# A change to a kernel

A Trainium2 kernel in raw Bass. Each change is traced through the code before it is run; then its result is given, and at the end why.

## The inputs

From the reference program:

~~~python
D_MODEL = 1024
BATCH = 1
SEQ = 512
DEPTH = 1
GRID_W = 64
CTX_LEN = 256
H_RET = 4
RET_DK = 128
RET_DV = 128
RET_W = H_RET * RET_DV
H_GDN = 4
GDN_DK = 128
GDN_DV = 128
GDN_W = H_GDN * GDN_DV
SHORT_CONV = 3
CHUNK = 128
ROPE_BASE = 10000.0
N_STATE = 2 * RET_W + 2 * GDN_W + 4 * H_GDN
N_QUERY = 2 * RET_W + 2 * GDN_W + 2 * D_MODEL
N_IN = N_STATE + N_QUERY
N_EXPERTS = 64
TOP_K = 8
N_GROUPS = 8
TOPK_GROUPS = 4
D_EXPERT = 256
D_SHARED = 256
ROUTED_SCALE = 2.5
EXPERT_BLOCK = 128
EPS = 1e-6
D_MIX = D_MODEL
CONV_CH = D_MIX // 2
CONV_WIDTH = 31
N_HEADS = 8
HEAD_DIM = (D_MIX - CONV_CH) // N_HEADS
ATTN_W = N_HEADS * HEAD_DIM
NA_ROWS = 8
NA_COLS = 16
QB_W = 16
KB_W = 32
N_EXPERTS_2 = 16
D_EXPERT_2 = 2048
EC_FACTOR = 2
N_MOD = 6
NEG_INF = -1e30
W_IN_COLS = 2 * CONV_CH + 3 * ATTN_W
_drawn_inputs = setup_inputs
def setup_inputs(seed=0):
    out = dict(first_inputs(seed))
    for name, value in second_inputs(seed + 1).items():
        if name != "x":
            out[name + "_2"] = value
    return out
def setup_inputs(seed=0):
    import zlib
    import numpy as np
    out = dict(_drawn_inputs(seed))
    spreads = {}
    factors = {'norm_mix_post': 3.65,
     'norm_ffn_post': 5.486,
     'ret_gn_w': 4.362,
     'gdn_norm_w': 4.1,
     'ctx_2': 3.268,
     'b_mod_2': 4.5,
     'norm_mix_g_2': 8.0,
     'conv_b_2': 8.0,
     'conv_ln_g_2': 8.0,
     'conv_ln_b_2': 8.0,
     'rpb_2': 8.0,
     'norm_ffn_g_2': 8.0}
    for name, (base, spread) in spreads.items():
        noise = np.random.default_rng([zlib.crc32(name.encode()), seed]).standard_normal(out[name].shape)
        drawn = base * np.exp(spread * noise) if base else spread * noise
        out[name] = jnp.asarray(drawn.astype(out[name].dtype))
    for name, factor in factors.items():
        out[name] = (out[name] * factor).astype(out[name].dtype)
    return out
~~~

## The kernel

This version passes the check below. Parts that the changes do not touch are left out, as marked.

~~~python
from contextlib import ExitStack
import concourse.bass as bass
import numpy as np
from concourse import mybir
ALU = mybir.AluOpType
ACT = mybir.ActivationFunctionType
F32 = mybir.dt.float32
I32 = mybir.dt.int32
U32 = mybir.dt.uint32
AX = mybir.AxisListType.X
EPS = 1e-6
NX, NC = 4, 2
NT = NX + NC
def mask_tables():
# ... lines 15 to 17 left out
    t["ident"] = (r == c)
# ... lines 19 to 23 left out
    for n, s in enumerate((1, 2, 4, 8, 16, 32, 64)):
        same = (r // (2 * s)) == (c // (2 * s))
# ... lines 26 to 29 left out
    t["row1"] = np.broadcast_to(c + 1, (128, 128))
    t["row128"] = np.broadcast_to(128 - c, (128, 128))
    t["selx"] = np.broadcast_to(r % 32 == 0, (128, 128))
    t["selc"] = np.broadcast_to(r % 32 == 1, (128, 128))
    t["kidx"] = np.concatenate([np.repeat(127 - r, 4, 1), np.repeat(r, 4, 1)], 1)
    t["iota"] = np.broadcast_to(np.arange(160), (128, 160))
    t["by64"] = np.broadcast_to(64 * np.arange(8), (128, 8))
    t["below"] = np.broadcast_to(np.where(r >= 64, 0.0, -1.0), (128, 1))
    t["odd"] = 2 * (r + 128 * np.arange(4)[None, :]) + 1
    g = np.arange(8)
    t["gless"] = np.broadcast_to((g[None, :] < g[:, None]).reshape(1, 64), (128, 64))
# ... lines 41 to 50 left out
    cols, at = {}, 0
# ... lines 52 to 57 left out
class Signal:
    def __init__(self, sem, unit):
        self.sem, self.unit, self.n, self.table, self.total = sem, unit, 0, {}, None
    def up(self, *step):
        self.n += self.unit
        assert self.total is None or self.n <= self.table[step], (step, self.n)
        if self.total is None:
            self.table[step] = self.n
        return self.sem, self.unit
    def at(self, *step):
        return self.sem, self.table[step] if self.total is not None else 0
    def now(self):
        return self.sem, self.n
    def end(self):
        return self.sem, self.total
class Signals:
# ... lines 74 to 79 left out
    def dma(self, name):
        return self(name, 16)
# ... lines 82 to 89 left out
        self.arena, self.at, self.hi = arena, lo, hi
# ... lines 91 to 95 left out
def per_row(ap, n, m):
    return ap.rearrange("p (n o) -> p n o", o=1).broadcast_to([128, n, m])
def per_col(ap, n):
    return ap.rearrange("p (o m) -> p o m", o=1).broadcast_to([128, n, ap.shape[1]])
def heads(ap):
    return ap.rearrange("p (h n) -> p h n", h=4)
def hs(h):
    return slice(h * 128, (h + 1) * 128)
class Kernel:
    W = 53100
    def __init__(self, nc, ctx, I, out):
        self.nc, self.I, self.out = nc, I, out
        self.S = Signals(nc, ctx)
        self.arena = ctx.enter_context(nc.sbuf_tensor("arena", [128, self.W], F32))
# ... lines 110 to 112 left out
        self.C = {k: self.CT[:, a:a + n] for k, (a, n) in CCOLS.items()}
        self.ident = self.C["ident"]
        self.C["iota64"] = self.C["iota"][:, 0:64]
        self.X0 = cst.at
        self.X = cst(4096).rearrange("p (t d) -> p t d", t=4)
        self.R0 = cst.at
        self.G1, self.A2, self.S2, self.G2 = cst(1024), cst(1024), cst(1024), cst(1024)
        self.msb = cst(1536).rearrange("p (b n) -> p b n", b=3)
        self.small, self.small_at = cst(1024), 0
        self.base1 = cst.at
        ar = self.area(self.base1)
        self.HT = ar(8 * 768).rearrange("p (k n) -> p k n", k=8)
        self.keep1 = ar.at
# ... lines 126 to 132 stand in the diff
        self.ovd = dram("ovd", [65, 1], I32)
        self.slotd = dram("slotd", [128, 130], I32)
    def area(self, lo, hi=None):
        return Area(self.arena, lo, hi or self.W)
    def tiny(self, n):
        self.small_at += n
        assert self.small_at <= 1024
        return self.small[:, self.small_at - n:self.small_at]
class Norm:
    def __init__(self, K, name, tiles, bufs, trash, ssc, dstT, banks):
        self.K, self.name, self.tiles, self.bufs, self.trash = K, name, tiles, bufs, trash
        self.ssc, self.dstT, self.banks = ssc, dstT, banks
        S = K.S
        self.mm, self.dve, self.act, self.pool = S("norm_mm"), S("norm_dve"), S("norm_act"), S("norm_pool")
    def bank(self, i, half):
        return self.K.ps[self.banks[(2 * i + half) % len(self.banks)]]
    def square(self, e, i):
        n, r = self.name, self.ssc[:, i:i + 1]
        e.wait_ge(*self.act.now())
        e.activation(self.trash, self.tiles[i][0], ACT.Square, accum_out=r).then_inc(*self.act.up(n, "sq", i))
# ... lines 153 to 156 left out
        src, A, _, _ = self.tiles[i]
# ... lines 158 to 167 left out
    def transpose(self, e, i):
        n, nb, N = self.name, len(self.bufs), len(self.banks)
        e.wait_ge(*self.pool.at(n, i))
        for half in range(2):
            before = 2 * i + half - N
            if before >= 0:
                e.wait_ge(*(self.dve if before % 2 else self.act).at(n, "out", before // 2))
            for q in range(4):
                x = e.transpose(self.bank(i, half)[:, hs(q)], self.bufs[i % nb][:, hs(half * 4 + q)], self.K.ident)
            x.then_inc(*self.mm.up(n, i, half))
# ... lines 178 to 208 left out
class Rows:
    def __init__(self, K, name, rows, gains, banks):
        self.K, self.name, self.rows, self.gains, self.banks = K, name, rows, gains, banks
        S = K.S
        self.mm, self.dve, self.act = S("rows_mm"), S("rows_dve"), S("rows_act")
    def spread(self, e, n):
        N = len(self.banks)
        _, j, sel, _, _ = self.rows[n]
# ... lines 217 to 226 left out
        dst, _, _, gain, _ = self.rows[n]
# ... lines 228 to 233 left out
        dst, _, _, gain, plus = self.rows[n]
# ... lines 235 to 241 left out
    def done(self, e):
        for n, row in enumerate(self.rows):
            last = all((r[3] is None) != (row[3] is None) for r in self.rows[n + 1:])
            if last:
                e.wait_ge(*(self.act if row[3] is None else self.dve).at(self.name, n, 1))
def first_rows(K):
    S, C, I, ps, msb = K.S, K.C, K.I, K.ps, K.msb
    ar = K.area(K.keep1)
# ... lines 250 to 252 left out
    ring = [ar(6144) for _ in range(3)]
    ss = K.tiny(6)
    piece = lambda k: ring[k // 3][:, (k % 3) * 2048:(k % 3 + 1) * 2048]
    came_w = [S.dma(f"modw{k}") for k in range(8)]
    came_c, came_c2, came_b, came_const = S.dma("cvec"), S.dma("cvec2"), S.dma("modb"), S.dma("consts")
    came_gain, came_x, came_cx = S.dma("gains"), S.dma("x"), S.dma("cx")
    mm, dve, act_ = S("first_mm"), S("first_dve"), S("first_act")
    rows = Rows(K, "first", [(S1c, 0, "selc", None, 0.0), (A1c, 1, "selc", 0, 1.0),
                             (S1x, 0, "selx", None, 0.0), (A1x, 1, "selx", 0, 1.0)], gains, range(3, 8))
    hb = [ring[0][:, i * 1024:(i + 1) * 1024] for i in range(3)]
    norm = Norm(K, "mix1", [(K.X[:, i, :], A1x, S1x, i * 128) if i < 4 else (cx[:, i - 4, :], A1c, S1c, i * 128)
                            for i in range(6)], hb, ring[1][:, 0:1024], ss, K.HT, range(8))
    K.norm1 = norm
# ... lines 266 to 323 left out
def projections(K):
    S, C, I, ps, HT = K.S, K.C, K.I, K.ps, K.HT
    ar = K.area(K.keep1)
    K.FM = FM = ar(12 * 772).rearrange("p (b n) -> p b n", b=12)
    K.RK = RK = ar(3072).rearrange("p (t n) -> p t n", t=6)
    K.RV = RV = ar(3072).rearrange("p (t n) -> p t n", t=6)
    K.RQ = RQ = ar(2048).rearrange("p (t n) -> p t n", t=4)
    K.GAB = GAB = ar(96).rearrange("p (t n) -> p t n", t=6)
    K.keep2 = ar.at
# ... lines 333 to 337 left out
    K.lg, K.alog, K.dtb = lgs[:, 0:8], lgs[:, 8:16], lgs[:, 16:24]
    came_w = [S.dma("win0"), S.dma("win1")]
    came_ab, came_cw, came_lg = S.dma("wab"), S.dma("convw"), S.dma("decays")
    mm, dve, act_, pool_ = S("proj_mm"), S("proj_dve"), S("proj_act"), S("proj_pool")
    K.proj_act, K.proj_dve, K.proj_pool, K.came_lg = act_, dve, pool_, came_lg
    SC = 128.0 ** -0.5
    groups = [("ab", 0, GAB[:, t, :], t, "A" if t % 2 == 0 else "V") for t in range(6)]
    for ci, (kind, b0) in enumerate((("g", 0), ("v", 4), ("q", 8)), 1):
# ... lines 346 to 348 left out
    for ci, (kind, M, tiles) in enumerate((("rk", RK, 6), ("rv", RV, 6), ("rq", RQ, 4)), 4):
        groups += [(kind, ci, M[:, t, :], t, "A") for t in range(tiles)]
    of = lambda ci: [i for i, g in enumerate(groups) if g[1] == ci]
# ... lines 352 to 362 left out
    def pe(e):
        K.norm1.done(e)
        e.wait_ge(*came_ab.at())
        for i, (kind, ci, dst, where, _) in enumerate(groups):
# ... lines 367 to 390 left out
    def act(e):
        K.norm1.done(e)
        for i, g in enumerate(groups):
# ... lines 394 to 400 left out
    def dve_(e):
        K.norm1.done(e)
        for i, g in enumerate(groups):
# ... lines 404 to 424 left out
    def pool(e):
        K.norm1.done(e)
        for n, c in enumerate((0, 513, 514, 771)):
# ... lines 428 to 430 left out
    K.proj_last = {kind: of(ci)[-1] for ci, kind in ((4, "rk"), (5, "rv"), (6, "rq"))}
    K.rope_k = Rope(K, "k", RK)
    K.rope_q = Rope(K, "q", RQ)
    return pe, dve_, act, pool, sp
class Rope:
    def __init__(self, K, name, M):
        C, S = K.C, K.S
        self.name, self.v, self.g = name, S("rope_dve"), S("rope_pool")
        self.cos = C["cos"].rearrange("p (t o d) -> p t o d", t=4, o=1).broadcast_to([128, 4, 4, 64])
        self.sin = C["sin"].rearrange("p (t o d) -> p t o d", t=4, o=1).broadcast_to([128, 4, 4, 64])
# ... lines 441 to 456 left out
class ModRows:
    def __init__(self, K, mring, mres):
        S, I = K.S, K.I
        self.K, self.mring = K, mring
# ... lines 461 to 464 left out
        self.came = [S.dma("modp0"), S.dma("modp1")]
        self.came_b, self.out = S.dma("modbias"), S.dma("modout")
        self.mm, self.dve = S("modrow_mm"), S("modrow_dve")
# ... lines 468 to 477 left out
        _, bm, _, b, dst = self.blocks[j]
# ... lines 479 to 508 left out
def by_heads(K):
    S, FM, ps = K.S, K.FM, K.ps
    ar = K.area(K.keep2)
    ar(128), ar(36)
    K.KT = KT = ar(3072).rearrange("p (h n) -> p h n", h=4)
    K.QT = QT = ar(2048).rearrange("p (h n) -> p h n", h=4)
    K.KM = KM = ar(3072).rearrange("p (t n) -> p t n", t=6)
    K.VM = VM = ar(3072).rearrange("p (t n) -> p t n", t=6)
    K.keep3 = ar.at
# ... lines 518 to 521 left out
    mm, dve, act_, pool_ = S("heads_mm"), S("heads_dve"), S("heads_act"), S("heads_pool")
    K.heads_mm, K.heads_dve, K.heads_act, K.heads_pool = mm, dve, act_, pool_
# ... lines 524 to 530 left out
    def pe(e):
        for s in (K.proj_dve, K.proj_act, K.proj_pool):
            e.wait_ge(*s.end())
        for i, (kind, t) in enumerate(groups):
# ... lines 535 to 541 left out
            for h in range(4):
# ... lines 543 to 546 left out
                x = e.transpose(p[:, hs(h)], src, K.ident)
# ... lines 548 to 553 left out
    def act(e):
        e.wait_ge(*K.proj_dve.end())
        for i in range(len(groups)):
            if i == N_TM:
                for name, r in (("k", rk), ("q", rq)):
                    e.wait_ge(*dve.at("sum", name))
# ... lines 560 to 564 left out
    def l2(e, name, M, tiles, r):
# ... lines 566 to 568 left out
        e.tensor_reduce(r, sqs[:, 0:n * 128].rearrange("p (a d) -> p a d", d=128), AX, ALU.add).then_inc(*dve.up("sum", name))
# ... lines 570 to 576 left out
    def dve_(e):
        e.wait_ge(*K.proj_act.end())
# ... lines 579 to 587 left out
    def pool(e):
        e.wait_ge(*mm.at(N_TM - 1))
        e.wait_ge(*K.proj_act.end())
        for name, M, tiles, last in (("k", KM, 6, 11), ("q", GQ, 4, 15)):
            n = tiles * 4
            m3 = M.rearrange("p t (h d) -> p (t h) d", h=4)
            e.wait_ge(*act_.at("out", last - 1))
            e.wait_ge(*dve.at("out", last))
            if name == "q":
                e.wait_ge(*dve.at("sum", "k"))
# ... lines 598 to 603 left out
def all_of(e, *signals):
    for s in signals:
        e.wait_ge(*s.end())
def retention(K):
    S, C, ps = K.S, K.C, K.ps
    RK, RV, RQ, FM, GAB = K.RK, K.RV, K.RQ, K.FM, K.GAB
    lg, alog, dtb = K.lg, K.alog, K.dtb
    fa = K.area(K.keep1, K.keep1 + 3088)
# ... lines 612 to 617 left out
    ar = K.area(K.keep3)
    QS = [ar(512), ar(512)]
    K.keep4 = ar.at
    ra = K.area(K.R0, K.R0 + 4096)
    K.RO = RO = ra(2048).rearrange("p (t n) -> p t n", t=4)
    K.GO = ra(2048).rearrange("p (t n) -> p t n", t=4)
# ... lines 624 to 626 left out
    K.LA = LA = K.tiny(48).rearrange("p (t n) -> p t n", t=6)
    K.BE = BE = K.tiny(48).rearrange("p (t n) -> p t n", t=6)
# ... lines 629 to 631 left out
    mm, dve, act_, pool_ = S("ret_mm"), S("ret_dve"), S("ret_act"), S("ret_pool")
    K.ret = (mm, dve, act_, pool_)
# ... lines 634 to 637 left out
    bank = {g: ps[i % 7] for i, g in enumerate(groups)}
# ... lines 639 to 650 left out
    def pe(e):
        all_of(e, K.heads_dve, K.heads_act)
        e.wait_ge(*K.rope_q.v.at("q", "done"))
        for i, g in enumerate(groups):
# ... lines 655 to 657 left out
            if g in T:
                src = RK if g[0] == "kt" else RQ
                for h in range(4):
                    x = e.transpose(p[:, hs(h)], src[:, g[1], hs(h)], K.ident)
# ... lines 662 to 682 left out
    def act(e):
# ... lines 684 to 693 left out
        for i, g in enumerate(T):
# ... lines 695 to 707 left out
    def dve_(e):
# ... lines 709 to 712 left out
        e.tensor_tensor(DT, DT, per_col(C["up"], 4), ALU.mult).then_inc(*dve.up("dt", 0))
# ... lines 714 to 716 left out
        for i, g in enumerate(T):
# ... lines 718 to 782 left out
def delta_rule(K):
    S, C, ps = K.S, K.C, K.ps
    KT, QT, KM, VM, LA, BE, GO = K.KT, K.QT, K.KM, K.VM, K.LA, K.BE, K.GO
    gw = K.area(K.keep1, K.keep2)
    gl = K.area(K.X0, K.X0 + 4096)
# ... lines 788 to 794 left out
    mm, dve, act_, pool_ = S("gdn_mm"), S("gdn_dve"), S("gdn_act"), S("gdn_pool")
    K.gdn = (mm, dve, act_, pool_)
    K.modrows = rows
# ... lines 798 to 804 left out
    for n, (s, d, t) in enumerate(units):
# ... lines 806 to 826 left out
    order = [(n, u) for tick in range(ticks) for n, ph in under_way(tick) for u in uses(n, ph)]
    bank = {x: ps[i % 7] for i, x in enumerate(order)}
    before = {x: order[i - 7] for i, x in enumerate(order) if i >= 7}
    def evacuated(e, x):
        n, u = x
        if u == "G":
            e.wait_ge(*dve.at(n, "rest"))
# ... lines 834 to 842 left out
    def left(e, n):
        if n >= 3:
            s, d, t = units[n - 3]
            last = "S" if s < 5 else "O"
            e.wait_ge(*mm.at(n - 3, last))
            e.wait_ge(*dve.at(n - 3, last))
# ... lines 849 to 855 left out
    def pe_phase(e, n, ph):
# ... lines 857 to 861 left out
        if ph == 0:
# ... lines 863 to 866 left out
            for h in range(4):
                x = e.matmul(p[:, hs(h)], la[:, h:h + 1].broadcast_to([128, 128]), C[tri], start=True, stop=True)
# ... lines 869 to 874 left out
        elif ph == 2:
            p = free(e, n, "T")
            e.wait_ge(*dve.at(n, "K"))
            for h in range(4):
                x = e.transpose(p[:, hs(h)], B["A"][:, hs(h)], K.ident)
# ... lines 880 to 942 left out
    def act_phase(e, n, ph):
        s, d, t = units[n]
        B = sets[n % 3]
        if ph == 0:
# ... lines 947 to 951 left out
            e.wait_ge(*dve.at(n, "rest"))
# ... lines 953 to 975 left out
    def dve_phase(e, n, ph):
# ... lines 977 to 981 left out
        if ph == 0:
# ... lines 983 to 991 left out
            e.tensor_tensor(B["neg"][:, 0:4], heads(p[:, :])[:, :, endc], B["g"], ALU.subtract).then_inc(*dve.up(n, "rest"))
# ... lines 993 to 998 left out
        elif ph == 2:
# ... lines 1000 to 1002 left out
            e.tensor_tensor(heads(B["XT"]), per_col(K.ident, 4), heads(B["XT"]), ALU.subtract).then_inc(*dve.up(n, ("XT", 0)))
# ... lines 1004 to 1029 left out
                    e.tensor_copy(S_[d], p[:, :]).then_inc(*dve.up(n, "S"))
# ... lines 1031 to 1034 left out
                    e.tensor_tensor(S_[d], S_[d], p[:, :], ALU.add).then_inc(*dve.up(n, "S"))
# ... lines 1036 to 1040 left out
    def pool_phase(e, n, ph):
# ... lines 1042 to 1049 left out
        elif ph == 2:
# ... lines 1051 to 1053 left out
            e.tensor_tensor(heads(B["X"]), per_col(K.ident, 4), heads(B["X"]), ALU.subtract).then_inc(*pool_.up(n, "X0"))
# ... lines 1055 to 1079 left out
def mixer_out(K):
    S, C, I, ps, HT, X = K.S, K.C, K.I, K.ps, K.HT, K.X
    RO, GO = K.RO, K.GO
    ar = K.area(K.keep1)
# ... lines 1084 to 1094 left out
    K.KFc = KFc = RYf[:, 0:1024].rearrange("p (b n) -> p b n", b=4)
    K.VTc = VTc = RYf[:, 1024:2048].rearrange("p (t n) -> p t n", t=2)
    K.A1x, K.S1x = GYf[:, 0:1024], GYf[:, 1024:2048]
    cbufs = [GT[:, i, 1024:2048] for i in range(2)]
    K.ss2 = ss2 = K.tiny(20)
    K.H2T = K.area(K.base1)(4096).rearrange("p (k n) -> p k n", k=8)
    r1, r2, r3 = K.tiny(16), K.tiny(16), K.tiny(16)
    K.ssm = ssm = K.tiny(12)
# ... lines 1103 to 1106 left out
    MT = K.area(K.keep1)(4096).rearrange("p (k n) -> p k n", k=8)
    HTc = K.area(K.base1 + 4096)(2048).rearrange("p (k n) -> p k n", k=8)
    came_gnw, came_x, came_gain, came_rows = S.dma("gnw"), S.dma("xagain"), S.dma("gainsout"), S.dma("rows2")
    came_w = [S.dma(f"wout{i}") for i in range(3)]
    mm, dve, act_, pool_ = S("out_mm"), S("out_dve"), S("out_act"), S("out_pool")
    K.mix = (mm, dve, act_, pool_)
    K.came_rows = came_rows
# ... lines 1114 to 1124 left out
    K.norm2, K.rows_first2 = norm, rows2
    came_cx, came_gain2, K.came_h2 = S.dma("cx2"), S.dma("gains2"), S.dma("h2rows")
# ... lines 1127 to 1131 left out
    bank = {g: ps[i % 8] for i, g in enumerate(groups)}
# ... lines 1133 to 1170 left out
    def pe(e):
        all_of(e, *K.gdn[1:])
        all_of(e, K.modrows.dve)
        for i, g in enumerate(groups):
# ... lines 1175 to 1184 left out
            elif g[0] in ("ryt", "gyt"):
# ... lines 1186 to 1189 left out
                for h in range(4):
                    x = e.transpose(p[:, hs(h)], (RO if g[0] == "ryt" else GO)[:, g[1], hs(h)], K.ident)
# ... lines 1192 to 1202 left out
            else:
                _, t, half = g
                e.wait_ge(*dve.at("merged", t, 1))
                for q in range(4):
                    x = e.transpose(p[:, hs(q)], GT[:, t, hs(half * 4 + q)], K.ident)
# ... lines 1208 to 1267 left out
    def act(e):
# ... lines 1269 to 1290 left out
        for t in range(4):
            O = GT[:, t, 0:1024]
# ... lines 1293 to 1328 left out
    def dve_(e):
# ... lines 1330 to 1338 left out
        e.tensor_reduce(r2, q1, AX, ALU.add).then_inc(*dve.up("sum"))
# ... lines 1340 to 1415 left out
def off(ap):
    return bass.IndirectOffsetOnAxis(ap=ap, axis=0)
# ... lines 1418 to 1421 left out
def experts(K):
    S, C, I, ps = K.S, K.C, K.I, K.ps
    H2T = K.H2T
    hi = K.area(K.base1 + 4096, K.keep1)
    XG = [hi(512) for _ in range(4)]
    ar = K.area(K.keep1)
    ar(4096)
    GUB, DNB = [], []
    for _ in range(3):
        GUB.append(ar(4096).rearrange("p (k n) -> p k n", k=8))
        DNB.append(ar(2048).rearrange("p (k n) -> p k n", k=2))
    K.after_ring = ar.at
# ... lines 1434 to 1437 left out
    OH, TMP = K.area(ar.at - 4096)(2048), ar(2048)
    rows = K.area(K.R0, K.R0 + 3072)
    Y = [rows(512) for _ in range(4)]
    XGT = [rows(512).rearrange("p (c n) -> p c n", c=4) for _ in range(2)]
    later = K.area(K.base1)
    HD, HDT = [later(128), later(128)], [later(128), later(128)]
    r256 = lambda: ar(256).rearrange("p (t n) -> p t n", t=4)
    SC_, BI, CA, SEL, POS, QF, T1 = (r256() for _ in range(7))
    Qi = CA
    M8 = TMP[:, 0:256]
    GS, KP, KQ, V8, IX, IXf, RS = ar(32), ar(32), ar(32), ar(32), ar(32), ar(32), ar(4)
    NR, CAPB, D, G1, G2, H, Z = (ar(64) for _ in range(7))
    cols = ar(8)
    ncol, nrc, rcol, capc, qc, novc, inclc = (cols[0:64, i:i + 1] for i in range(7))
    T8 = ar(8)
    ERK, NOV, EXI = ar(64), ar(1), ar(MORE)
    SLf, SLi, Pi, Bi, Pf, Bf = (ar(32) for _ in range(6))
    E0, TB, GI, WS = (later(160) for _ in range(4))
    HS, HST = [Y[0][:, 0:256], Y[0][:, 256:512]], [Y[1][:, 0:256], Y[1][:, 256:512]]
    PSI, PSW = PP[:, :, 0, :], PP[:, :, 1, :]
# ... lines 1458 to 1468 stand in the diff
    tke = lambda ap: ap.rearrange("p (t k e) -> p t k e", t=4, k=8)
    byk = lambda ap: ap.rearrange("p t (o e) -> p t o e", o=1).broadcast_to([128, 4, 8, 64])
    f8 = lambda ap: ap.rearrange("p t (g n) -> p (t g) n", g=8)
    gu2 = lambda ap: ap.rearrange("p (j u f) -> p j u f", j=2, u=2)
    ranks = [r for q in range(32) for r in (q, 32 + q)]
    blocks = [(w, b) for w, r in enumerate(ranks, 1) for b in ((r, 64 + r) if r < RANKS2 else (r,))]
    N = len(blocks)
    last_of = {w: i for i, (w, _) in enumerate(blocks)}
    order = [0, *range(1, blocks[MID][0]), None, *range(blocks[MID][0], 65)]
    number = {w: n for n, w in enumerate(order)}
    def place_of(w):
        return (number[w] + 2) % 3
    def freed(e, n, kind):
        w = order[n - 3]
        if w is None:
            e.wait_ge(o["end"], 16)
# ... lines 1485 to 1491 left out
            ex = 0 if isinstance(e, Count) else e.value_load(ERK.bitcast(I32)[0:1, ranks[w - 1]:ranks[w - 1] + 1], min_val=0, max_val=63)
        if n >= 3:
            freed(e, n, "gu")
        e.dma_start(GUB[r], I["w_gu"][bass.ds(ex, 1)][0] if w else I["w_gus"]).then_inc(*came_gu[r].up(w))
        if n >= 3:
            freed(e, n, "dn")
        e.dma_start(DNB[r], I["w_dn"][bass.ds(ex, 1)][0] if w else I["w_dns"]).then_inc(*came_dn[r].up(w))
    def sp(e):
        e.wait_ge(*K.mix[0].at("k", 3))
        K.rows_first2.done(e)
        e.dma_start(wrt, I["w_rt"]).then_inc(*came_wr.up())
        e.dma_start(rbias, I["rbias"]).then_inc(*came_rb.up())
        load(e, 0)
# ... lines 1505 to 1511 stand in the diff
        e.dma_start(K.ovd[0:1, :], NOV.bitcast(I32)[0:1, :]).then_inc(*came_ov.up(0))
        e.dma_start(K.ovd[1:1 + MORE, :].rearrange("e o -> o (e)"), EXI.bitcast(I32)[0:1, :]).then_inc(*came_ov.up(1))
        load(e, 2)
        e.wait_ge(*act_.at("ws"))
        e.dma_start(K.slotd[:, 1:65], GI.bitcast(I32)[:, BLOCKS:BLOCKS + 64]).then_inc(*came_ov.up(2))
        e.dma_start(K.slotd[:, 65:129], WS.bitcast(I32)[:, BLOCKS:BLOCKS + 64]).then_inc(*came_ov.up(3))
        for n, w in enumerate(order):
            if w is None:
                ov_sp(e, n)
            elif w > 2:
                if n >= 3 and order[n - 3] is None:
                    ov_end(e)
                load(e, w)
    def pe(e):
# ... lines 1526 to 1548 left out
        e.matmul(ps[5][0:2, 64:128], C["tok"][0:64, 0:1].broadcast_to([64, 2]), H[0:64, :], start=True, stop=True).then_inc(*mm.up("ranks"))
        e.wait_ge(*dve.at("novc"))
        e.matmul(ps[7][:, 128:192], novc.broadcast_to([64, 128]), C["sup"][0:64, 0:64], start=True, stop=True)
        e.matmul(ps[7][:, 192:194], novc.broadcast_to([64, 128]), C["ones"][0:64, 0:2], start=True, stop=True)
        e.matmul(ps[7][0:64, 194:196], C["up"][0:64, 0:64], novc.broadcast_to([64, 2]), start=True, stop=True).then_inc(*mm.up("over"))
# ... lines 1554 to 1568 left out
        for u in range(2):
            for j in range(2):
                x = e.matmul(ps[7][64 * j:64 * j + 64, u * 160:u * 160 + 160], K.ident[:, 64 * u:64 * u + 64], TB, start=True, stop=True, skip_group_check=True)
        x.then_inc(*mm.up("table2"))
        tokens_T(e, 0)
        for i in range(N + 1):
            if i == MID:
                ov_pe(e)
            if i < N:
                w = blocks[i][0]
                e.wait_ge(*came_gu[place_of(w)].at(w))
                e.wait_ge(*dve.at("xt", i))
# ... lines 1581 to 1601 left out
            if i < N:
# ... lines 1603 to 1605 left out
                e.transpose(ps[2 + i % 2][:, 0:128], HD[i % 2], K.ident).then_inc(*mm.up("hidT", i))
# ... lines 1607 to 1612 left out
    def shared_hid(e, n):
# ... lines 1614 to 1616 left out
        for j in range(2):
            x = e.transpose(ps[2][:, hs(j)], HS[n % 2][:, hs(j)], K.ident)
        x.then_inc(*mm.up("s_hidT", n))
    def shared_y(e, n):
        if n == 0:
            e.wait_ge(*came_dn[2].at(0))
        else:
            e.wait_ge(*act_.at("s_y", n - 1, 1))
        e.wait_ge(*act_.at("s_hidT", n))
        for c in range(2):
            for j in range(2):
                x = e.matmul(ps[3 + c][:, :], HST[n % 2][:, hs(j)], DNB[2][:, j, c * 512:(c + 1) * 512], start=(j == 0), stop=(j == 1))
        x.then_inc(*mm.up("s_dn", n))
    def shared_down(e, n):
# ... lines 1631 to 1637 stand in the diff
        if i == 1:
# ... lines 1639 to 1645 stand in the diff
        e.wait_ge(*mm.at("route"))
        e.activation(SC_, ps[5][:, 0:256].rearrange("p (t n) -> p t n", t=4), ACT.Sigmoid).then_inc(*act_.up("score"))
        shared_act1(e, 0)
        shared_act1(e, 1)
        shared_act2(e, 0)
        shared_act3(e, 0)
        shared_act2(e, 1)
        shared_act3(e, 1)
        shared_act1(e, 2)
        shared_act2(e, 2)
        shared_act1(e, 3)
        shared_act3(e, 2)
        shared_act2(e, 3)
# ... lines 1659 to 1662 left out
        for i in range(N + 1):
# ... lines 1664 to 1670 left out
            if i > 0:
                q = i - 1
                e.wait_ge(*mm.at("dn", q))
                if q >= 4:
                    e.wait_ge(*yout[q % 4].at(q - 4))
                b = blocks[q][1]
                e.activation(Y[q % 4], ps[4 + q % 2][:, :], ACT.Copy, scale=WS[:, b:b + 1]).then_inc(*act_.up("y", q))
            if i < N:
                e.wait_ge(*mm.at("hidT", i))
                e.activation(HDT[i % 2], ps[2 + i % 2][:, 0:128], ACT.Copy).then_inc(*act_.up("hidT", i))
    def shared_act1(e, n):
        e.wait_ge(*mm.at("s_gu", n))
        if n >= 2:
            e.wait_ge(*mm.at("s_hidT", n - 2))
        p = gu2(ps[n % 2][:, :])
        h = HS[n % 2].rearrange("p (j f) -> p j f", j=2)
        up = XGT[n % 2].rearrange("p c n -> p (c n)")[:, 0:256].rearrange("p (j f) -> p j f", j=2)
        e.activation(h, p[:, :, 0, :], ACT.Silu).then_inc(*act_.up("s_silu", n))
        e.activation(up, p[:, :, 1, :], ACT.Copy).then_inc(*act_.up("s_up", n))
    def shared_act2(e, n):
        e.wait_ge(*mm.at("s_hidT", n))
# ... lines 1692 to 1698 stand in the diff
        e.dma_start(yd0t[n], SY[n % 2]).then_inc(*began[n % 2].up(n))
    def top8(e):
        o4 = OH[:, 0:256].rearrange("p (t a b) -> p t a b", t=4, a=8)
        o5 = OH[:, 256:512].rearrange("p (t a b) -> p t a b", t=4, a=8)
        gj = GS.rearrange("p (t o n) -> p t o n", t=4, o=1).broadcast_to([128, 4, 8, 8])
        gi = GS.rearrange("p (t n o) -> p t n o", t=4, o=1).broadcast_to([128, 4, 8, 8])
        m3 = M8.rearrange("p (n k) -> p n k", n=32)
        e.wait_ge(*act_.at("score"))
        e.wait_ge(*came_rb.at())
        e.tensor_tensor(BI, SC_, per_col(rbias, 4), ALU.add).then_inc(*dve.up("biased"))
        e.wait_ge(*dve.now())
        for n in range(32):
            e.max(M8[:, n * 8:n * 8 + 8], BI[:, n // 8, (n % 8) * 8:(n % 8) * 8 + 8]).then_inc(*dve.up("best2", n))
# ... lines 1712 to 1714 left out
        e.tensor_tensor(o4, gj, gi, ALU.is_gt).then_inc(*dve.up("over"))
# ... lines 1716 to 1720 left out
        e.tensor_tensor(OH[:, 0:256], OH[:, 0:256], OH[:, 256:512], ALU.add).then_inc(*dve.up("over", 1))
# ... lines 1722 to 1734 left out
        for t in range(4):
            e.max_index(IX.bitcast(U32)[:, t * 8:t * 8 + 8], V8[:, t * 8:t * 8 + 8], CA[:, t, :]).then_inc(*dve.up("topi", t))
        e.wait_ge(*dve.now())
        e.tensor_copy(IXf, IX.bitcast(U32)).then_inc(*dve.up("topf"))
# ... lines 1739 to 1755 left out
    def place(e):
# ... lines 1757 to 1817 left out
        e.tensor_tensor(PSI.rearrange("p (t n) j -> p t n j", t=4), PSW.rearrange("p (t n) j -> p t n j", t=4),
                        C["odd"].rearrange("p (t n j) -> p t n j", n=1, j=1).broadcast_to([128, 4, 8, 64]), ALU.mult).then_inc(*dve.up("PSI"))
# ... lines 1820 to 1828 left out
        e.scalar_tensor_tensor(out=GI.bitcast(I32), in0=ps[7][:, 0:160], scalar=C["below"], in1=E0, op0=ALU.add, op1=ALU.add).then_inc(*dve.up("slots"))
    def dve_(e):
        K.norm2.done(e)
        all_of(e, K.mix[0])
        e.memset(XGf, 0.0).then_inc(*dve.up("clear"))
# ... lines 1834 to 1837 left out
        for i in range(N):
            if i == MID:
                ov_dve(e)
            e.wait_ge(*act_.at("silu", i))
            e.tensor_tensor(HD[i % 2], HD[i % 2], ps[i % 2][:, 128:256], ALU.mult).then_inc(*dve.up("hid", i))
            if i + 1 < N:
                tokens_dve(e, i + 1)
    def tokens_dve(e, i):
        e.wait_ge(*mm.at("xt", i))
        if i >= 2:
            e.wait_ge(*mm.at("gu", i - 2))
        else:
            e.wait_ge(*pool_.at("s_hid", 3))
# ... lines 1851 to 1861 stand in the diff
        for n in range(4):
            e.wait_ge(*act_.at("s_up", n))
            h, up = HS[n % 2], XGT[n % 2].rearrange("p c n -> p (c n)")[:, 0:256]
            e.tensor_tensor(h, h, up, ALU.mult).then_inc(*pool_.up("s_hid", n))
        e.wait_ge(*dve.at("PSI"))
# ... lines 1867 to 1889 stand in the diff
    def more(e):
        all_of(e, came_ov)
        return e.value_load(K.ovd[0:1, 0:1], min_val=1, max_val=MORE)
    counts = {}
    def ov_sp(e, k):
        freed(e, k, "gu")
        freed(e, k, "dn")
        if isinstance(e, Count):
            return
        counts["sp"] = n = more(e)
        e.dma_start(K.ovd[64:65, :], K.ovd[0:1, :]).then_inc(o["free"], 16)
        with e.Fori(0, n) as i:
            ex = e.value_load(K.ovd[bass.ds(i + 1, 1), 0:1], min_val=0, max_val=63)
# ... lines 1903 to 1907 left out
    def ov_end(e):
# ... lines 1909 to 1911 left out
        e.dma_start(K.ovd[64:65, :], K.ovd[0:1, :]).then_inc(o["end"], 16)
    def ov_pool(e):
        if isinstance(e, Count):
            return
        with e.Fori(0, more(e)) as i:
# ... lines 1917 to 1919 left out
            e.indirect_dma_start(xr, None, K.h2d2, off(gcol.bitcast(U32)), bounds_check=1023, oob_is_err=False).then_inc(o["xg"], 16)
# ... lines 1921 to 1923 left out
            e.indirect_dma_start(K.yd[0], off(gcol.bitcast(U32)), yb, None, bounds_check=1023, oob_is_err=False,
# ... lines 1925 to 1927 left out
    def ov_pe(e):
        if isinstance(e, Count):
            return
        with e.Fori(0, more(e)) as i:
            e.wait_ge(o["xg"], i * 16 + 16)
            for c in range(4):
                x = e.transpose(b_t[:, hs(c)], xr[:, hs(c)], K.ident)
            x.then_inc(o["xt"], 1)
# ... lines 1936 to 1943 left out
            e.transpose(b_ht[:, 0:128], hd, K.ident).then_inc(o["ht"], 1)
# ... lines 1945 to 1950 left out
    def ov_dve(e):
        if isinstance(e, Count):
            return
        with e.Fori(0, more(e)) as i:
            e.wait_ge(o["xt"], i + 1)
            e.tensor_copy(xtr, heads(b_t[:, :])).then_inc(o["xc"], 1)
            e.wait_ge(o["si"], i + 1)
            e.tensor_tensor(hd, hd, b_gu[:, 128:256], ALU.mult).then_inc(o["hm"], 1)
            e.wait_ge(o["ht"], i + 1)
            e.tensor_copy(hdt, b_ht[:, 0:128]).then_inc(o["hc"], 1)
            e.wait_ge(o["dn"], i + 1)
            e.tensor_scalar(yb, b_dn[:, :], wcol, None, ALU.mult).then_inc(o["yc"], 1)
    def ov_act(e):
        if isinstance(e, Count):
            return
        with e.Fori(0, more(e)) as i:
            e.wait_ge(o["gu"], i + 1)
            e.activation(hd, b_gu[:, 0:128], ACT.Silu).then_inc(o["si"], 1)
    K.moe = (mm, dve, act_, pool_, *yout)
    return pe, dve_, act, pool, sp
# ... lines 1971 to 1989 stand in the diff
        begin(e)
    def act(e):
        begin(e)
        for t in range(4):
            r = ss2[:, 16 + t:17 + t]
            e.wait_ge(*dve.at("sum", t))
            e.wait_ge(*act_.now())
            e.activation(trash, YA[t], ACT.Square, accum_out=r).then_inc(*act_.up("sq", t))
            e.wait_ge(*act_.now())
            e.activation(r, r, ACT.Sqrt, bias=K.eps, scale=1.0 / 1024).then_inc(*act_.up("rms", t))
            if t:
                square(e, t - 1)
            if t > 1:
                norm_x.out_act(e, t - 2)
        square(e, 3)
        norm_x.out_act(e, 2)
        norm_x.out_act(e, 3)
    def square(e, t):
# ... lines 2008 to 2016 stand in the diff
        r = ss2[:, 16 + t:17 + t]
        e.wait_ge(*act_.at("rms", t))
        e.reciprocal(r, r).then_inc(*dve.up("rms", t))
        e.wait_ge(*dve.now())
        e.scalar_tensor_tensor(out=X[:, t, :], in0=YB[t], scalar=r, in1=X[:, t, :], op0=ALU.mult, op1=ALU.add).then_inc(*dve.up("x", t))
    def dve_(e):
        begin(e)
        for t in range(4):
            total(e, t)
            if t:
                norm_x.scale(e, t - 1)
            residual(e, t)
# ... lines 2029 to 2037 left out
def projections2(K):
    S, I, ps, HT = K.S, K.I, K.ps, K.HT
    ar = K.area(K.keep1 + 2048)
    fm = lambda n: ar(4 * n).rearrange("p (b n) -> p b n", b=4)
    K.QF, K.KF = QF, KF = fm(512), fm(512)
    K.VT = VT = ar(2048).rearrange("p (t n) -> p t n", t=4)
    K.VC, K.CY, K.YCT, K.YAT = VC, CY, YCT, YAT = fm(542), fm(512), fm(512), fm(512)
    K.RPB = [ar(896).rearrange("p (m n) -> p m n", m=14) for _ in range(2)]
    cw = fm(32)
    K.lnr = lnr = ar(1024)
    gain = ar(1024)
    K.keep5 = ar.at
    wr = [ar(4096), ar(4096), K.area(K.keep1 + 12504)(4096)]
    came_cw, K.came_ln, came_gain = S.dma("convw2"), S.dma("lnr"), S.dma("gains2")
    came_w = [S.dma("win2_0"), S.dma("win2_1"), S.dma("win2_2")]
    mm, dve, act_, pool_ = S("proj2_mm"), S("proj2_dve"), S("proj2_act"), S("proj2_pool")
    K.proj2 = (mm, dve, act_, pool_)
    norm = K.norm3
    K.rows_b2 = rows = Rows(K, "block2b", [(K.G1, 2, "selx", None, 0.0), (K.S2, 3, "selx", None, 0.0), (K.G2, 5, "selx", None, 0.0),
                                           (K.A2, 4, "selx", 0, 1.0)], gain.rearrange("p (n d) -> p n d", n=1), range(4, 8))
    of = {"v": 0, "sg": 1, "vc": 2, "q": 3, "k": 4}
    order = [("v", 0), ("v", 1), *(("sg", f) for f in range(4)), *(("vc", f) for f in range(4)), ("v", 2), ("v", 3),
             *(("q", f) for f in range(4)), *(("k", f) for f in range(4))]
    groups = [(kind, of[kind], where) for kind, where in order]
    chunk, place = (4, 1, 0, 2, 3), (0, 1, 2, 1, 0)
    number = {g: i for i, g in enumerate(order)}
# ... lines 2064 to 2076 left out
    def pe(e):
        for i, (kind, ci, where) in enumerate(groups):
# ... lines 2079 to 2103 left out
    def act(e):
        norm.done(e)
        for i, (kind, _, where) in enumerate(groups):
# ... lines 2107 to 2144 left out
def attention(K):
    S, C, I, ps = K.S, K.C, K.I, K.ps
    QF, KF, VT, CY, YAT, KFc, VTc = K.QF, K.KF, K.VT, K.CY, K.YAT, K.KFc, K.VTc
    at_ = K.area(K.keep5)
# ... lines 2149 to 2155 left out
    wo_area = K.area(K.keep5 + 3072)
    K.wo = wo = [wo_area(4096).rearrange("p (k n) -> p k n", k=8) for _ in range(2)]
    K.YM = YM = K.VC.rearrange("p b n -> p (b n)")[:, 0:2048].rearrange("p (t n) -> p t n", t=4)
    CY4 = CY.rearrange("p b n -> p (b n)").rearrange("p (t n) -> p t n", t=4)
    came_r = [S.dma(f"rpb{i}") for i in range(4)]
    K.came_wo = came_wo = [S.dma("wo2_0"), S.dma("wo2_1")]
    mm, dve, act_, pool_ = S("att_mm"), S("att_dve"), S("att_act"), S("att_pool")
    K.att = (mm, dve, act_, pool_)
    PARTS = (((0, 0, 4),), ((0, 4, 2), (1, 0, 2)), ((1, 2, 4),))
    on_dve = lambda part, n: part == 0 or (part == 2 and n % 2 == 1)
# ... lines 2166 to 2203 left out
    def pe(e):
        all_of(e, *K.proj2)
        for n in range(20):
# ... lines 2207 to 2212 left out
            if n == 0:
                for t in range(4):
                    if t >= 2:
                        e.wait_ge(*act_.at("ym", t - 2))
                    for b in range(4):
                        x = e.transpose(ps[6 + t % 2][:, hs(b)], CY[:, b, hs(t)], K.ident)
# ... lines 2219 to 2230 left out
    def spread(e, n):
# ... lines 2232 to 2234 left out
        for part in range(3):
            for k in range(4):
                j = part * 4 + k
                x = e.transpose(ps[3 + part][:, hs(k)], SB[n % 2][:, j // 6, hs(j % 6)], K.ident)
            x.then_inc(*mm.up("spread", n, part))
# ... lines 2240 to 2253 left out
    def pt(e, n, part, sig):
# ... lines 2255 to 2257 left out
        e.wait_ge(*mm.at("spread", n, part))
        for i, k, m in PARTS[part]:
            p = ps[3 + part]
# ... lines 2261 to 2263 left out
            if sig is dve:
                e.tensor_copy(d, s).then_inc(*dve.up("pt", n, part))
            else:
                e.activation(d, s, ACT.Copy).then_inc(*act_.up("pt", n, part))
    def act(e):
        all_of(e, *K.proj2)
        for n in range(20):
# ... lines 2271 to 2280 left out
            if 1 <= n <= 16:
                for part in range(3):
                    if not on_dve(part, n - 1):
                        pt(e, n - 1, part, act_)
# ... lines 2285 to 2298 left out
    def dve_(e):
        all_of(e, *K.proj2)
        for n in range(20):
# ... lines 2302 to 2318 left out
            if 1 <= n <= 16:
                for part in range(3):
                    if on_dve(part, n - 1):
                        pt(e, n - 1, part, dve)
# ... lines 2323 to 2329 left out
            if n == 0:
                e.wait_ge(*act_.at("ym", 3))
                e.tensor_reduce(m4, YM, AX, ALU.add).then_inc(*dve.up("sum"))
            if n == 1:
                e.wait_ge(*dve.at("sum"))
# ... lines 2335 to 2342 left out
def mixer_out2(K):
# ... lines 2344 to 2352 left out
    def pe(e):
        all_of(e, *K.att)
        for i, g in enumerate(groups):
# ... lines 2356 to 2358 left out
            if g[0] == "yct":
                for h in range(4):
                    x = e.transpose(p[:, hs(h)], YM[:, g[1], hs(h)], K.ident)
# ... lines 2362 to 2378 left out
    def dve_(e):
# ... lines 2380 to 2384 left out
        for i, g in enumerate(groups[4:], 4):
# ... lines 2386 to 2394 left out
def experts2(K):
    S, C, I, ps, X = K.S, K.C, K.I, K.ps, K.X
    early = K.area(K.base1)
    slots = [early(2048) for _ in range(7)]
    ar = K.area(early.at)
# ... lines 2400 to 2405 left out
    XG = [ar(1024) for _ in range(2)]
# ... lines 2407 to 2421 left out
    came_wr, came_gf, kept = S.dma("wrt2"), S.dma("late2"), S.dma("h2rows2")
    came = [S.dma(f"ring{i}") for i in range(NR)]
    came_xg = [S.dma("xs0"), S.dma("xs1")]
    sent = S.dma("out")
    mm, dve, act_, pool_ = S("ec_mm"), S("ec_dve"), S("ec_act"), S("ec_pool")
    norm = Norm(K, "ffn2", [(X[:, t, :], K.A2, K.S2, t * 128) for t in range(4)], [H2[:, t, :] for t in range(4)], XG[0], ss2[:, 8:12], H2T, range(8))
# ... lines 2428 to 2433 left out
    at = {u: i for i, u in enumerate(pieces)}
# ... lines 2435 to 2438 left out
    def sp(e):
        all_of(e, *K.att)
        for i, (kind, n, q) in enumerate(pieces):
# ... lines 2442 to 2461 left out
        for s in S.by.values():
            if s.total:
                e.wait_ge(*s.end())
# ... lines 2465 to 2468 left out
    def pe(e):
# ... lines 2470 to 2478 left out
        for t in range(4):
            x = e.transpose(ps[4][0:16, hs(t)], AF[:, t, :], K.ident)
        x.then_inc(*mm.up("affT"))
        e.wait_ge(*dve.at("indices"))
        eye = K.ident[0:16, 0:16].rearrange("p (q o) -> p o q", o=2)
        for o in range(2):
            r = slice(64 * o, 64 * o + 64)
            e.matmul(ps[6][r, 0:16], IXf, K.ident[0:16, 0:16], start=True, stop=True, skip_group_check=True)
            e.matmul(ps[6][r, 16:32], TOPV, K.ident[0:16, 0:16], start=True, stop=True, skip_group_check=True)
# ... lines 2488 to 2491 left out
        for n in range(17):
# ... lines 2493 to 2496 left out
            if n < 16:
                for c in range(2):
# ... lines 2499 to 2503 left out
                    for j in range(4):
                        x = e.transpose(ps[5][:, hs(j)], HID[:, c, hs(j)], K.ident)
# ... lines 2506 to 2510 left out
    def tokens_T(e, q):
        e.wait_ge(*came_xg[q % 2].at(q))
        for half in range(2):
            if q:
                e.wait_ge(*dve.at("add", 2 * q - 2, 3, half))
            for j in range(4):
                x = e.transpose(ps[6 + half][:, hs(j)], XG[q % 2][:, hs(half * 4 + j)], K.ident)
# ... lines 2518 to 2562 left out
    def act(e):
# ... lines 2564 to 2580 left out
        for t in range(4):
            r = ss2[:, 12 + t:13 + t]
            e.wait_ge(*dve.at("add", 15, t, 1))
            e.activation(XG[t % 2], X[:, t, :], ACT.Square, accum_out=r).then_inc(*act_.up("sq", t))
# ... lines 2585 to 2596 left out
    def dve_(e):
# ... lines 2598 to 2611 left out
        for i in range(8):
            top, ix = TOPV[:, 8 * i:8 * i + 8], IXr.bitcast(U32)[:, 8 * i:8 * i + 8]
# ... lines 2614 to 2619 left out
        e.tensor_copy(IXf, IXr.bitcast(U32)).then_inc(*dve.up("indices"))
# ... lines 2621 to 2624 left out
        e.wait_ge(*came_gf.end())
# ... lines 2626 to 2661 left out
    def final(e, t):
# ... lines 2663 to 2666 left out
        e.wait_ge(*came_gf.end())
        e.scalar_tensor_tensor(out=X[:, t, :], in0=X[:, t, :], scalar=r, in1=gfin, op0=ALU.mult, op1=ALU.mult).then_inc(*dve.up("final", t))
    def pool(e):
# ... lines 2670 to 2678 left out
        for q in range(8):
            if q >= 2:
                e.wait_ge(*mm.at("tokens", q - 2, 1))
            e.indirect_dma_start(XG[q % 2], None, K.h2d, off(IDP.bitcast(U32)[:, q:q + 1])).then_inc(*came_xg[q % 2].up(q))
# ... lines 2683 to 2714 left out
def layouts(i):
# ... lines 2716 to 2727 left out
    rows = lambda *v: np.ascontiguousarray(np.broadcast_to(np.stack(v)[None], (128, len(v), v[0].shape[0])))
# ... lines 2729 to 2760 left out
    A["tokens_2"] = np.broadcast_to(np.arange(512, dtype=np.float32), (128, 512))
# ... lines 2762 to 2789 left out
~~~

## The check

Each version is built for the chip and then run in the instruction-level simulator with its race detector on. The run must end, and the outputs must be finite and agree with the reference within bounds. A version can fail by a data race, a semaphore race, a deadlock, NaN or inf, wrong values, a read of memory that it has not written, or a refusal by the build. The simulator fills memory that was never written with NaN and refuses most reads of bytes that still belong to an earlier tile.

## Change 1, to the kernel above

~~~diff
--- before.py
+++ after.py
@@ -126,7 +126,7 @@
         self.eps = self.tiny(1)
         self.scT = [self.tiny(16).rearrange("p (k n) -> p k n", k=8) for _ in range(2)]
         dram = lambda name, shape, t: nc.dram_tensor(name, shape, t).ap()
-        self.yd = [dram(f"yd{i}", [1024, 512], F32) for i in range(2)]
+        self.yd = [dram(f"yd{i}", [1024, 512], F32) for i in range(3)]
         self.modd = dram("modd", [128, 3, 512], F32)
         self.h2d = dram("h2d", [512, 1024], F32)
         self.h2d2 = self.h2d.rearrange("t (h d) -> (t h) d", h=2)
@@ -1458,11 +1458,11 @@
     XGf = K.area(K.base1 + 4096)(2048)
     SY = [XGf[:, 0:1024], XGf[:, 1024:2048]]
     yd0t = K.yd[0].rearrange("(t p h) d -> t p (h d)", t=4, h=2)
-    yd1t = K.yd[1].rearrange("(p r) d -> p r d", p=128)
+    rest = [y.rearrange("(p r) d -> p r d", p=128) for y in K.yd[1:]]
     BS = [TMP[:, i * 160:(i + 1) * 160] for i in range(12)]
     came_wr, came_rb = S.dma("wrt"), S.dma("rbias")
     came_gu, came_dn = [S.dma(f"gu{i}") for i in range(3)], [S.dma(f"dn{i}") for i in range(3)]
-    came_xg, yout = [S.dma(f"xg{i}") for i in range(4)], [S.dma(f"yout{i}") for i in range(4)]
+    came_xg, yout = [S.dma(f"xg{i}") for i in range(6)], [S.dma(f"yout{i}") for i in range(4)]
     mm, dve, act_, pool_ = S("moe_mm"), S("moe_dve"), S("moe_act"), S("moe_pool")
     began, zeroed = [S.dma("sums0"), S.dma("sums1")], S.dma("zeros")
     o3 = lambda ap: ap.rearrange("p (n e) -> p n e", e=64)
@@ -1505,7 +1505,8 @@
         K.norm2.done(e)
         all_of(e, K.came_h2, *K.mix)
         e.wait_ge(*dve.at("clear"))
-        e.dma_start(yd1t, XGf[:, 0:512].rearrange("p (o d) -> p o d", o=1).broadcast_to([128, 8, 512])).then_inc(*zeroed.up())
+        for i, y in enumerate(rest):
+            e.dma_start(y, XGf[:, 0:512].rearrange("p (o d) -> p o d", o=1).broadcast_to([128, 8, 512])).then_inc(*zeroed.up(i))
         e.wait_ge(*dve.at("erk"))
         load(e, 1)
         e.wait_ge(*dve.at("exi"))
@@ -1631,7 +1632,7 @@
         shared_hid(e, n)
         shared_y(e, n)
     def tokens_T(e, i):
-        e.wait_ge(*came_xg[i % 4].at(i))
+        e.wait_ge(*came_xg[i % 6].at(i))
         if i >= 2:
             e.wait_ge(*dve.at("xt", i - 2))
         p = ps[6 + i % 2]
@@ -1639,7 +1640,7 @@
             e.wait_ge(*dve.at("slots"))
             e.wait_ge(*act_.at("ws"))
         for c in range(4):
-            x = e.transpose(p[:, hs(c)], XG[i % 4][:, hs(c)], K.ident)
+            x = e.transpose(p[:, hs(c)], XG[i % 6][:, hs(c)], K.ident)
         x.then_inc(*mm.up("xt", i))
     def act(e):
         K.norm2.done(e)
@@ -1692,7 +1693,7 @@
         e.activation(HST[n % 2], ps[2][:, 0:256], ACT.Copy).then_inc(*act_.up("s_hidT", n))
     def shared_act3(e, n):
         e.wait_ge(*mm.at("s_dn", n))
-        e.wait_ge(*(began[n % 2].at(n - 2) if n >= 2 else zeroed.at()))
+        e.wait_ge(*(began[n % 2].at(n - 2) if n >= 2 else zeroed.end()))
         for c in range(2):
             e.activation(SY[n % 2][:, c * 512:(c + 1) * 512], ps[3 + c][:, :], ACT.Copy).then_inc(*act_.up("s_y", n, c))
         e.wait_ge(*act_.now())
@@ -1851,11 +1852,11 @@
         e.tensor_copy(XGT[i % 2], heads(ps[6 + i % 2][:, :])).then_inc(*dve.up("xt", i))
     def gather(e, i):
         if i < N:
-            if i >= 4:
-                e.wait_ge(*mm.at("xt", i - 4))
+            if i >= 6:
+                e.wait_ge(*mm.at("xt", i - 6))
             b = blocks[i][1]
-            e.indirect_dma_start(XG[i % 4], None, K.h2d2, off(GI.bitcast(U32)[:, b:b + 1]), bounds_check=1023,
-                                 oob_is_err=False).then_inc(*came_xg[i % 4].up(i))
+            e.indirect_dma_start(XG[i % 6], None, K.h2d2, off(GI.bitcast(U32)[:, b:b + 1]), bounds_check=1023,
+                                 oob_is_err=False).then_inc(*came_xg[i % 6].up(i))
     def pool(e):
         K.norm2.done(e)
         all_of(e, K.came_h2)
@@ -1867,23 +1868,25 @@
         e.tensor_tensor(PSW, PSW, per_row(WK, 32, 64), ALU.mult).then_inc(*pool_.up("PSW"))
         e.wait_ge(*dve.at("slots"))
         all_of(e, *began, zeroed)
-        for i in range(4):
+        for i in range(6):
             gather(e, i)
         for i in range(N):
             if i == MID - 1:
-                e.wait_ge(*yout[(i - 1) % 4].at(i - 1))
+                last = (i - 1) // 3 * 3
+                e.wait_ge(*yout[last % 4].at(last))
                 ov_pool(e)
-            gather(e, i + 4)
+            gather(e, i + 6)
             e.wait_ge(*act_.at("y", i))
-            if i >= 2:
-                e.wait_ge(*yout[(i - 2) % 4].at(i - 2))
+            if i >= 3:
+                e.wait_ge(*yout[(i - 3) % 4].at(i - 3))
             b = blocks[i][1]
-            e.indirect_dma_start(K.yd[i % 2], off(GI.bitcast(U32)[:, b:b + 1]), Y[i % 4], None, bounds_check=1023,
+            e.indirect_dma_start(K.yd[i % 3], off(GI.bitcast(U32)[:, b:b + 1]), Y[i % 4], None, bounds_check=1023,
                                  oob_is_err=False, compute_op=ALU.add).then_inc(*yout[i % 4].up(i))
     o = {n: S("o_" + n).sem for n in ("idx", "w", "xg", "xt", "xc", "gu", "si", "hm", "ht", "hc", "dn", "yc", "yw", "free", "end")}
     came_ov = S.dma("ovn")
     pdump = K.tiny(1)
     gcol, wcol = K.tiny(1), K.tiny(1)
+    XG += [later(512), later(512)]
     xr, yb, hd, hdt = later(512), later(512), later(128), later(128)
     xtr = later(512).rearrange("p (c n) -> p c n", c=4)
     b_gu, b_dn, b_t, b_ht = ps[MID % 2], ps[(MID + 1) % 2], ps[6 + (MID + 1) % 2], ps[2 + MID % 2]
@@ -1971,19 +1974,20 @@
 def combine(K):
     S, ps, X = K.S, K.ps, K.X
     at = K.area(K.keep1 + 8192)
-    YA, YB = [at(1024) for _ in range(4)], [at(1024) for _ in range(4)]
-    trash, trash2 = at(1024), at(1024)
-    tile = [K.yd[i].rearrange("(t p h) d -> t p (h d)", t=4, h=2) for i in range(2)]
+    YA, YB, YC = ([at(1024) for _ in range(4)] for _ in range(3))
+    late = K.area(K.keep1 + 28672)
+    trash, trash2 = late(1024), late(1024)
+    tile = [K.yd[i].rearrange("(t p h) d -> t p (h d)", t=4, h=2) for i in range(3)]
     ss2 = K.ss2
-    came_y = [S.dma(f"ring{i}") for i in range(8)]
+    came_y = [S.dma(f"ring{i}") for i in range(12)]
     dve, act_ = S("comb_dve"), S("comb_act")
     norm_x = Norm(K, "mix2x", [(X[:, t, :], K.A1x, K.S1x, t * 128) for t in range(4)], YA, trash2, ss2[:, 0:4], K.HT, range(4, 8))
     K.norm3, K.comb = norm_x, dve
     def sp(e):
         all_of(e, *K.moe)
         for t in range(4):
-            for i, Y in ((0, YA), (1, YB)):
-                e.dma_start(Y[t], tile[i][t]).then_inc(*came_y[2 * t + i].up("y", t))
+            for i, Y in enumerate((YA, YB, YC)):
+                e.dma_start(Y[t], tile[i][t]).then_inc(*came_y[3 * t + i].up("y", t))
     def begin(e):
         e.wait_ge(*came_y[0].at("y", 0))
     def pe(e):
@@ -2008,9 +2012,12 @@
         e.wait_ge(*dve.at("x", t))
         norm_x.square(e, t)
     def total(e, t):
-        e.wait_ge(*came_y[2 * t].at("y", t))
-        e.wait_ge(*came_y[2 * t + 1].at("y", t))
-        e.tensor_tensor(YA[t], YA[t], YB[t], ALU.add).then_inc(*dve.up("sum", t))
+        e.wait_ge(*came_y[3 * t].at("y", t))
+        e.wait_ge(*came_y[3 * t + 1].at("y", t))
+        e.tensor_tensor(YA[t], YA[t], YB[t], ALU.add).then_inc(*dve.up("part", t))
+        e.wait_ge(*dve.now())
+        e.wait_ge(*came_y[3 * t + 2].at("y", t))
+        e.tensor_tensor(YA[t], YA[t], YC[t], ALU.add).then_inc(*dve.up("sum", t))
         e.wait_ge(*dve.now())
         e.tensor_tensor(YB[t], YA[t], K.G2, ALU.mult).then_inc(*dve.up("gained", t))
     def residual(e, t):
~~~

### Trace

1. Hunks in order.
- `K.yd` grows from 2 to 3 DRAM tensors.
- `rest` replaces `yd1t`; `came_xg` goes from 4 to 6 semaphores.
- Two zeroing DMAs replace one, keyed `zeroed.up(i)`.
- `tokens_T` indexes `came_xg` and `XG` modulo 6.
- `shared_act3` waits `zeroed.end()`.
- `gather` has depth 6 and waits `xt` of i-6.
- Pool primes 6 gathers, scatters to `yd[i % 3]` and waits on scatter i-3; before `ov_pool` it waits on `last`.
- `XG += [later(512), later(512)]` shifts `xr`, `yb`, `hd`, `hdt`, `xtr`.
- `combine` adds `YC`, moves the trash tiles to `keep1 + 28672`, uses 12 ring semaphores and adds a second sum.

2. Zeroing. Each `rest` view is 128 x 8 x 512, matching the broadcast source. The keys (0,) and (1,) give 16 and 32 on one semaphore. An intermediate count would prove nothing with two DMAs in flight, but every printed wait is for the total, `zeroed.end()` in `shared_act3` and `all_of(e, *began, zeroed)` on Pool among them. ScalarE overwrites `SY[0]`, whose first half is the zero source, only after 32. In the counting build `end()` is already what `all_of` calls, so its form is not new. `yd[0]` is filled by four stores of 256 rows, 1024 in all. `yd[1]` and `yd[2]` are zeroed in full, so every accumulate finds written bytes.

3. The new gather tiles. `later` starts at `base1`. `HD` and `HDT` take 512 words, and the four 160-word tables bring it to 1152. `XG[4]` is 1152..1664 and `XG[5]` is 1664..2176. Then `xr` and `yb` reach 3200, `hd` and `hdt` 3456, and `xtr` 3968. `XG[0..3]` start at 4096, so nothing touches them. `XG +=` extends the list in place before the returned functions run.

4. These tiles lie over `H2T` (4096 words from `base1`). Can a gather land while PE still reads it for the shared expert? Pool waits for all `began`. The store for n=3 is issued by ScalarE after `s_y` 3, which waited `s_dn` 3, which lies behind the hidden values and `s_gu` 3. The routing matmul precedes the score. All of those `H2T` reads are therefore finished before the first gather. `xr`, `yb`, `hd`, `hdt` and `xtr` sit inside the same region and are first used later still.

5. Gather ring. Trips 0..5 fill the six tiles with no wait. At i=0, `gather(6)` waits `xt` 0 and rewrites `XG[0]`; at i=1, `gather(7)` waits `xt` 1 and rewrites `XG[1]`. For a middle i=30, `gather(36)` waits `xt` 30, and 36 % 6 = 30 % 6 = 0. In the last six trips `i < N` stops it. `xt` i precedes `y` i in PE's work, so Pool waits on nothing that needs its own later gather. Each `came_xg` semaphore has one DMA in flight, because the next follows PE's read, and PE waited for the earlier one.

6. Scatter ring. i=0,1,2 go to `yd[0]`, `yd[1]`, `yd[2]`; i=3 waits `yout[0].at(0)` and goes to `yd[0]`; i=4 waits `yout[1].at(1)` and goes to `yd[1]`. Accumulating DMAs to the same bytes lose additions unless the later one waits for the earlier one's semaphore, as the Trainium skill's DMA page states; every same-tensor pair is exactly 3 apart and has that wait. Up to three scatters are in flight, on three different `yout` semaphores out of four. `Y[q % 4]` is rewritten only after `yout` of q-4. `K.moe` holds all four `yout`, so the last scatters are awaited before `combine` reads.

7. Overflow loop. It accumulates into `yd[0]`. At i = MID-1, `last = (i - 1) // 3 * 3` is the greatest multiple of 3 at most MID-2. If MID were 48, i is 47 and `last` is 45, on `yout[1]`; scatter 46 in flight is in `yd[1]`. Earlier `yd[0]` scatters were awaited before `last` was issued. Whether scatter MID-1 may itself hit `yd[0]` right after the loop depends on the `yw` wait among the omitted lines 1925-1927; it cannot be settled from print. Pool reaches the loop needing no block's `y` past MID-2, which is produced before PE's `ov_pe`, so no cycle appears.

8. `combine` space. From `keep1 + 8192`, 12 tiles end at `keep1 + 20480`; `late` covers 28672..30720. The experts phase reaches `keep1 + 22528` with its weight ring alone, and its listed tiles carry it past `keep1 + 30720` (`TMP`, seven 256-word tiles and the rest, with `OH` backing onto 4096 words), so the new top fits what already fits.

9. The next phase's buffers. `projections2` from `keep1 + 2048`: `QF`, `KF`, `VT` to 8192, `VC` to 10360, three 2048s to 16504, `RPB` to 18296, `cw` to 18424, `lnr` to 19448, `gain` to 20472. So `wr[0]` is 20472..24568 and `wr[1]` is 24568..28664. `late` at 28672 clears both. `YC`, at 16384..20480, overlaps `lnr`, nearly all of `gain`, and the first 8 words of `wr[0]`. The old tiles ended at 18432 and already overlapped `cw` and 8 words of `lnr`. Could an early load of `gain` or `wr[0]` race with the `YC` loads or the new sum? The loads and their waits are among the omitted lines of `projections2`. `K.comb` is exported for such waits, but what uses it is not printed. This remains the open risk; same-queue issue would not order those DMAs.

10. `total`. Keys 3t, 3t+1, 3t+2 run from 0 to 11, each ring semaphore used once here and awaited before its tile is read. The in-place second sum waits `dve.now()` after `part`. The `ACT.Square` of `YA[t]` in `act` waits `sum`, which now follows all three terms. All operands are SBUF float32, two inputs, starting at partition 0. `experts2` reuses the ring names after `all_of(e, *K.att)`.

11. Weighing. No printed line yields a fault. The riskiest new accumulates are closed by `yout[(i - 3) % 4].at(i - 3)` and the `last` wait; the new tiles over `H2T` are closed by `all_of(e, *began, zeroed)`. The remaining exposure is `YC` against prefetches whose lines are not printed, which would be a data race. The forecast is a pass, with a race as the chief alternative.

Verdict before the run: it passes the check (chance of passing: 63 in 100).

### Result

The version failed with a data race.

~~~text
RaceCondition: Single-core race (core 0)
WRITE(arena) without proper synchronization with prior op WRITE(arena) that updates ring11 to 16, but this WRITE only waited on ring11 >= 0. Both are SDMA packets (numbered per (queue, engine) ring, over the whole run, in the order their producers registered them): prior is packets on HWDGE queue of SP (qSPDynamicHW) engines 0,1,2,3,4,5,6,7,8,9,10,11,12,13,14,15 (#283 on engine 0); current is packets on HWDGE queue of SP (qSPDynamicHW) engines 0,1,2,3,4,5,6,7,8,9,10,11,12,13,14,15 (#284 on engine 0): same ring (engine 0), but no packet from #283 up to (not including) #284 carries DMB or WB, an [cut]
Prior Instruction I-19206 :  SP DMACopy out=[dt.float32@arena_set+40377:[[53100, 128], [1, 1024]]] in=[dt.float32@yd2_set+393216:[[1024, 128], [1, 1024]]] queue=qSPDynamicHW mode=Copy oob_is_err=True cce_op=AluOpType.bypass single_packet=False ant_dge_precooked=True  update:S[ring11]+=16
Current Instruction I-19207 :  SP DMACopy out=[dt.float32@arena_set+41393:[[53100, 128], [1, 4096]]] in=[dt.float32@in_w_in_2_set+2097152:[[4096, 128], [1, 4096]]] queue=qSPDynamicHW mode=Copy oob_is_err=True cce_op=AluOpType.bypass single_packet=False ant_dge_precooked=True  update:S[win2_0]+=16
~~~

## Trying a fix

Step 9 found it: `YC[3]`, 40377..41401 with `ring11`, shares 8 words with `wr[0]`, loaded from 41393 with `win2_0`; the message is cut. `YC` also covers `lnr` and `gain`. It needs space without prefetches: `keep1 + 4096` to 8192, the former `GUB[0]`; the trash tiles return.

~~~diff
--- before.py
+++ after.py
@@ -1975,7 +1975,8 @@
     S, ps, X = K.S, K.ps, K.X
     at = K.area(K.keep1 + 8192)
-    YA, YB, YC = ([at(1024) for _ in range(4)] for _ in range(3))
-    late = K.area(K.keep1 + 28672)
-    trash, trash2 = late(1024), late(1024)
+    YA, YB = [at(1024) for _ in range(4)], [at(1024) for _ in range(4)]
+    trash, trash2 = at(1024), at(1024)
+    third = K.area(K.keep1 + 4096)
+    YC = [third(1024) for _ in range(4)]
     tile = [K.yd[i].rearrange("(t p h) d -> t p (h d)", t=4, h=2) for i in range(3)]
     ss2 = K.ss2
~~~

`YC` now clears every `wr`, `gain` and `lnr`. Its loads follow `K.moe`, so the last reads of `GUB[0]` are over. Its new neighbours in time are `KF` and `VT`: ScalarE passes `norm.done(e)` first, and VectorE has already waited for each `sum`. The other tiles are back where the starting kernel had them. Omitted waits, or a later fault that this race hid, are the remaining risk, and a pass is expected. Chance of passing: 86 in 100.

The patched version passed the check.

The pass confirms that moving `YC` off `wr[0]` closes the race. It cures the fault by space, adds no wait and keeps the third sum tensor. Only the change's move of the trash tiles is given up, which `YC` at `keep1 + 4096` makes unnecessary. The overlaps of `YC` with `wr[2]`, `RPB`, `cw`, `lnr` and `gain` went in the same edit. The patched version was not run on a chip.

## Why change 1 failed

The rule comes from the Trainium skill's DMA page: a later DMA's write on the same queue is not ordered after an earlier DMA's write, and only a wait for the full semaphore count shows that the first has landed. Before the change the `at` tiles ended at `keep1` + 18432, clear of `wr[0]` at 20472, so its load needed no wait for them.

A chip could be harmed: the late writer corrupts either the first 8 weight words of `wr[0]` in each partition or the tail of `YC[3]`. Even if they land in order, nothing seen makes the weight load wait until `total(e, 3)` has read that tail.

The trace in hindsight. Step 9 had the right overlap and named a race with an early load, but step 11 forecast a pass because no printed line showed a fault. That assumed that some existing wait covered the new pair.

The printed code spoke against it. The passing kernel gave the `wr[0]` load no reason to wait for `combine`, and no hunk touches `projections2`. `late` at 28672, just past `wr[1]`'s end at 28664, suggests that the two were meant to stay clear.

Step 9 also lumped `lnr` and `gain` with `wr[0]`, said "nearly all of `gain`" where `YC` covered all of it (19448..20472), and left out that `YC` also covered `RPB` from its start at 16504 and `cw`. It left out `wr[2]` at 12504..16600, which already overlapped `YB` and the first trash tile and in the failing version met `YC[0]` too. The patched version keeps only the starting kernel's overlaps of these kinds: `wr[2]` with `YB` and `trash`, `RPB` with `trash` and `trash2`, and `trash2` with `cw` and 8 words of `lnr`. No race was reported there.

To carry over. When a change lengthens a run of tiles at a fixed offset, compare its whole new range with the next phase's buffers, above all its DMA targets: a prefetch into a buffer that used to be disjoint had no need of a wait, so even an 8-word overlap should be suspected of a race until a wait, direct or through other waits, is found that orders the two.
